# Rescheduling of the SSM pipeline step: ScalarE's reload DMAs, VectorE's output evacuation and TensorE's table matmuls

A Trainium2 kernel in raw Bass, reviewed for correctness before it was run.

## The reference

~~~python
import math
import jax, jax.numpy as jnp
from jax import lax
import numpy as np
D_MODEL = 1024
BATCH = 1
SEQ = 512
DEPTH = 1
DEC_BATCH = 1
DEC_SEQ = 64
PAST_LEN = 512
CHUNK = 64
SSM_WIDTH = D_MODEL
SSM_GROUP = 16
SSM_GROUPS = SSM_WIDTH // SSM_GROUP
SSM_STATE = 64
N_HEADS = 16
HEAD_DIM = 64
N_KV_HEADS = 4
Q_PER_KV = N_HEADS // N_KV_HEADS
ATT_WIDTH = N_HEADS * HEAD_DIM
KV_WIDTH = N_KV_HEADS * HEAD_DIM
WINDOW = 128
WIN_CHUNKS = WINDOW // CHUNK
N_MEM = 256
X_HEADS = 4
X_HEAD_DIM = D_MODEL // X_HEADS
X_WIDTH = X_HEADS * X_HEAD_DIM
D_FF = 4 * D_MODEL
EPS = 1e-6
NEG_INF = -1e30
OFF_Q = SSM_WIDTH
OFF_K = OFF_Q + ATT_WIDTH
OFF_V = OFF_K + KV_WIDTH
OFF_GS = OFF_V + KV_WIDTH
OFF_GA = OFF_GS + D_MODEL
IN_WIDTH = OFF_GA + D_MODEL
kernel_name = "hybrid_s5_swa_streaming_step"
def rmsnorm(x, g):
    x32 = x.astype(jnp.float32)
    y = x32 * lax.rsqrt(jnp.mean(x32 * x32, axis=-1, keepdims=True) + EPS) * g.astype(jnp.float32)
    return y.astype(x.dtype)
def cmul(ar, ai, br, bi):
    return ar * br - ai * bi, ar * bi + ai * br
def alibi_slopes():
    h = jnp.arange(1, N_HEADS + 1, dtype=jnp.float32)
    return jnp.exp2(-8.0 * h / N_HEADS)
def ssm_discretize(a_re, a_im, log_dt, b_re, b_im):
    dt = jnp.exp(log_dt.astype(jnp.float32))[:, None]
    ar = a_re.astype(jnp.float32)
    ai = a_im.astype(jnp.float32)
    mag = jnp.exp(dt * ar)
    abar_re = mag * jnp.cos(dt * ai)
    abar_im = mag * jnp.sin(dt * ai)
    den = ar * ar + ai * ai
    nr = abar_re - 1.0
    ni = abar_im
    f_re = (nr * ar + ni * ai) / den
    f_im = (ni * ar - nr * ai) / den
    br = b_re.astype(jnp.float32)
    bi = b_im.astype(jnp.float32)
    bbar_re, bbar_im = cmul(f_re[..., None], f_im[..., None], br, bi)
    return abar_re, abar_im, bbar_re, bbar_im
def scan_combine(e1, e2):
    a1r, a1i, b1r, b1i = e1
    a2r, a2i, b2r, b2i = e2
    ar, ai = cmul(a2r, a2i, a1r, a1i)
    br, bi = cmul(a2r, a2i, b1r, b1i)
    return ar, ai, br + b2r, bi + b2i
def ssm_block(u, h_re, h_im, disc, c_re, c_im):
    abar_re, abar_im, bbar_re, bbar_im = disc
    bsz, length = u.shape[0], u.shape[1]
    ug = u.reshape(bsz, length, SSM_GROUPS, SSM_GROUP)
    bu_re = jnp.einsum('blgk,gpk->blgp', ug, bbar_re)
    bu_im = jnp.einsum('blgk,gpk->blgp', ug, bbar_im)
    ah_re, ah_im = cmul(abar_re, abar_im, h_re, h_im)
    bu_re = bu_re.at[:, 0].add(ah_re)
    bu_im = bu_im.at[:, 0].add(ah_im)
    a_re = jnp.broadcast_to(abar_re, bu_re.shape)
    a_im = jnp.broadcast_to(abar_im, bu_im.shape)
    _, _, s_re, s_im = lax.associative_scan(scan_combine, (a_re, a_im, bu_re, bu_im), axis=1)
    y = (jnp.einsum('blgp,gkp->blgk', s_re, c_re.astype(jnp.float32))
         - jnp.einsum('blgp,gkp->blgk', s_im, c_im.astype(jnp.float32)))
    return y.reshape(bsz, length, SSM_WIDTH), s_re[:, -1], s_im[:, -1]
def ssm_prompt(u, disc, c_re, c_im):
    bsz, length = u.shape[0], u.shape[1]
    n_chunks = length // CHUNK
    ub = u.reshape(bsz, n_chunks, CHUNK, SSM_WIDTH).transpose(1, 0, 2, 3)
    h0 = jnp.zeros((bsz, SSM_GROUPS, SSM_STATE), jnp.float32)
    def step(carry, u_blk):
        y_blk, hr, hi = ssm_block(u_blk, carry[0], carry[1], disc, c_re, c_im)
        return (hr, hi), y_blk
    (h_re, h_im), y = lax.scan(step, (h0, h0), ub)
    return y.transpose(1, 0, 2, 3).reshape(bsz, length, SSM_WIDTH), h_re, h_im
def band_attention(q, k, v, key_valid, sinks):
    nq, ns = q.shape[2], k.shape[2]
    scores = jnp.einsum('bnqkrd,bnskd->bnkrqs', q, k).astype(jnp.float32) * (HEAD_DIM ** -0.5)
    dist = jnp.abs(WINDOW + jnp.arange(nq)[:, None] - jnp.arange(ns)[None, :]).astype(jnp.float32)
    slopes = alibi_slopes().reshape(N_KV_HEADS, Q_PER_KV)[:, :, None, None]
    scores = scores - slopes * dist
    scores = jnp.where(key_valid[None, :, None, None, None, :], scores, NEG_INF)
    sink = sinks.astype(jnp.float32).reshape(N_KV_HEADS, Q_PER_KV)[:, :, None, None]
    m = jnp.maximum(jnp.max(scores, axis=-1, keepdims=True), sink)
    p = jnp.exp(scores - m)
    denom = jnp.sum(p, axis=-1, keepdims=True) + jnp.exp(sink - m)
    probs = (p / denom).astype(v.dtype)
    return jnp.einsum('bnkrqs,bnskd->bnqkrd', probs, v)
def swa_prompt(q, k, v, sinks):
    bsz, length = q.shape[0], q.shape[1]
    n_chunks = length // CHUNK
    qb = q.reshape(bsz, n_chunks, CHUNK, N_KV_HEADS, Q_PER_KV, HEAD_DIM)
    def band(t):
        tp = jnp.pad(t, ((0, 0), (WINDOW, 0), (0, 0), (0, 0)))
        blocks = tp.reshape(bsz, n_chunks + WIN_CHUNKS, CHUNK, N_KV_HEADS, HEAD_DIM)
        return jnp.concatenate([blocks[:, w:w + n_chunks] for w in range(WIN_CHUNKS + 1)], axis=2)
    key_pos = jnp.arange(n_chunks)[:, None] * CHUNK - WINDOW + jnp.arange(WINDOW + CHUNK)[None, :]
    out = band_attention(qb, band(k), band(v), key_pos >= 0, sinks)
    return out.reshape(bsz, length, ATT_WIDTH), k[:, -WINDOW:], v[:, -WINDOW:]
def swa_sample(q, k, v, cache_k, cache_v, sinks):
    bsz, nq = q.shape[0], q.shape[1]
    kk = jnp.concatenate([cache_k, k], axis=1)
    vv = jnp.concatenate([cache_v, v], axis=1)
    qb = q.reshape(bsz, 1, nq, N_KV_HEADS, Q_PER_KV, HEAD_DIM)
    valid = jnp.ones((1, WINDOW + nq), dtype=bool)
    out = band_attention(qb, kk[:, None], vv[:, None], valid, sinks)
    return out.reshape(bsz, nq, ATT_WIDTH), kk[:, -WINDOW:], vv[:, -WINDOW:]
def cross_attention(h, mk, mv, w_xq, w_xo):
    bsz, length = h.shape[0], h.shape[1]
    q = (h @ w_xq).reshape(bsz, length, X_HEADS, X_HEAD_DIM)
    s = jnp.einsum('blhd,bmhd->bhlm', q, mk).astype(jnp.float32) * (X_HEAD_DIM ** -0.5)
    p = jax.nn.softmax(s, axis=-1).astype(mv.dtype)
    o = jnp.einsum('bhlm,bmhd->blhd', p, mv).reshape(bsz, length, X_WIDTH)
    return o @ w_xo
def layer_forward(x, lp, mem_kv, ssm_h, win_kv):
    bsz, length = x.shape[0], x.shape[1]
    h = rmsnorm(x, lp['norm_mix_pre'])
    z = h @ lp['w_in']
    u, q, k, v, g_s, g_a = jnp.split(z, [OFF_Q, OFF_K, OFF_V, OFF_GS, OFF_GA], axis=-1)
    q = q.reshape(bsz, length, N_HEADS, HEAD_DIM)
    k = k.reshape(bsz, length, N_KV_HEADS, HEAD_DIM)
    v = v.reshape(bsz, length, N_KV_HEADS, HEAD_DIM)
    disc = ssm_discretize(lp['ssm_a_re'], lp['ssm_a_im'], lp['ssm_log_dt'], lp['ssm_b_re'], lp['ssm_b_im'])
    u32 = u.astype(jnp.float32)
    if ssm_h is None:
        y_ssm, h_re, h_im = ssm_prompt(u32, disc, lp['ssm_c_re'], lp['ssm_c_im'])
        att, win_k, win_v = swa_prompt(q, k, v, lp['attn_sinks'])
    else:
        y_ssm, h_re, h_im = ssm_block(u32, ssm_h[0], ssm_h[1], disc, lp['ssm_c_re'], lp['ssm_c_im'])
        att, win_k, win_v = swa_sample(q, k, v, win_kv[0], win_kv[1], lp['attn_sinks'])
    y_ssm = jax.nn.gelu(y_ssm + lp['ssm_d'].astype(jnp.float32) * u32)
    y_ssm = (y_ssm * jax.nn.sigmoid(y_ssm @ lp['w_glu'])).astype(x.dtype)
    mixed = jax.nn.sigmoid(g_s) * (y_ssm @ lp['p_ssm']) + jax.nn.sigmoid(g_a) * (att @ lp['p_att'])
    x = x + rmsnorm(mixed @ lp['w_out'], lp['norm_mix_post'])
    h = rmsnorm(x, lp['norm_x_pre'])
    x = x + rmsnorm(cross_attention(h, mem_kv[0], mem_kv[1], lp['w_xq'], lp['w_xo']), lp['norm_x_post'])
    h = rmsnorm(x, lp['norm_ff_pre'])
    x = x + rmsnorm(jnp.square(jax.nn.relu(h @ lp['w_ff1'])) @ lp['w_ff2'], lp['norm_ff_post'])
    return x, (win_k, win_v, h_re, h_im)
def setup_inputs(seed: int = 0) -> dict:
    key = jax.random.key(seed)
    ks = iter(jax.random.split(key, 48))
    f32 = jnp.float32
    def nrm(shape, scale):
        return jax.random.normal(next(ks), shape, f32) * scale
    def gain():
        return 1.0 + nrm((DEPTH, D_MODEL), 0.05)
    a_im = jnp.pi * jnp.arange(SSM_STATE, dtype=f32)
    return {
        'x_prompt': nrm((BATCH, SEQ, D_MODEL), 1.0),
        'x_sample': nrm((DEC_BATCH, DEC_SEQ, D_MODEL), 1.0),
        'mem_prompt': nrm((BATCH, N_MEM, D_MODEL), 1.0),
        'cache_win_k': nrm((DEPTH, DEC_BATCH, WINDOW, N_KV_HEADS, HEAD_DIM), 1.0),
        'cache_win_v': nrm((DEPTH, DEC_BATCH, WINDOW, N_KV_HEADS, HEAD_DIM), 1.0),
        'state_ssm_re': nrm((DEPTH, DEC_BATCH, SSM_GROUPS, SSM_STATE), 0.3),
        'state_ssm_im': nrm((DEPTH, DEC_BATCH, SSM_GROUPS, SSM_STATE), 0.3),
        'cache_mem_k': nrm((DEPTH, DEC_BATCH, N_MEM, X_HEADS, X_HEAD_DIM), 1.0),
        'cache_mem_v': nrm((DEPTH, DEC_BATCH, N_MEM, X_HEADS, X_HEAD_DIM), 1.0),
        'norm_mix_pre': gain(),
        'norm_mix_post': gain(),
        'w_in': nrm((DEPTH, D_MODEL, IN_WIDTH), D_MODEL ** -0.5),
        'ssm_a_re': -0.5 + nrm((DEPTH, SSM_GROUPS, SSM_STATE), 0.01),
        'ssm_a_im': a_im + nrm((DEPTH, SSM_GROUPS, SSM_STATE), 0.01),
        'ssm_log_dt': jax.random.uniform(next(ks), (DEPTH, SSM_GROUPS), f32, math.log(1e-3), math.log(1e-1)),
        'ssm_b_re': nrm((DEPTH, SSM_GROUPS, SSM_STATE, SSM_GROUP), (2 * SSM_GROUP) ** -0.5),
        'ssm_b_im': nrm((DEPTH, SSM_GROUPS, SSM_STATE, SSM_GROUP), (2 * SSM_GROUP) ** -0.5),
        'ssm_c_re': nrm((DEPTH, SSM_GROUPS, SSM_GROUP, SSM_STATE), SSM_STATE ** -0.5),
        'ssm_c_im': nrm((DEPTH, SSM_GROUPS, SSM_GROUP, SSM_STATE), SSM_STATE ** -0.5),
        'ssm_d': nrm((DEPTH, SSM_WIDTH), 1.0),
        'w_glu': nrm((DEPTH, SSM_WIDTH, SSM_WIDTH), SSM_WIDTH ** -0.5),
        'attn_sinks': nrm((DEPTH, N_HEADS), 0.5),
        'p_ssm': nrm((DEPTH, SSM_WIDTH, D_MODEL), SSM_WIDTH ** -0.5),
        'p_att': nrm((DEPTH, ATT_WIDTH, D_MODEL), ATT_WIDTH ** -0.5),
        'w_out': nrm((DEPTH, D_MODEL, D_MODEL), D_MODEL ** -0.5),
        'norm_x_pre': gain(),
        'norm_x_post': gain(),
        'norm_mem': gain(),
        'w_xq': nrm((DEPTH, D_MODEL, X_WIDTH), D_MODEL ** -0.5),
        'w_xk': nrm((DEPTH, D_MODEL, X_WIDTH), D_MODEL ** -0.5),
        'w_xv': nrm((DEPTH, D_MODEL, X_WIDTH), D_MODEL ** -0.5),
        'w_xo': nrm((DEPTH, X_WIDTH, D_MODEL), X_WIDTH ** -0.5),
        'norm_ff_pre': gain(),
        'norm_ff_post': gain(),
        'w_ff1': nrm((DEPTH, D_MODEL, D_FF), D_MODEL ** -0.5),
        'w_ff2': nrm((DEPTH, D_FF, D_MODEL), D_FF ** -0.5),
    }
def reference(x_prompt, x_sample, mem_prompt, cache_win_k, cache_win_v, state_ssm_re, state_ssm_im,
              cache_mem_k, cache_mem_v, norm_mix_pre, norm_mix_post, w_in, ssm_a_re, ssm_a_im, ssm_log_dt,
              ssm_b_re, ssm_b_im, ssm_c_re, ssm_c_im, ssm_d, w_glu, attn_sinks, p_ssm, p_att, w_out,
              norm_x_pre, norm_x_post, norm_mem, w_xq, w_xk, w_xv, w_xo, norm_ff_pre, norm_ff_post,
              w_ff1, w_ff2):
    params = dict(norm_mix_pre=norm_mix_pre, norm_mix_post=norm_mix_post, w_in=w_in,
                  ssm_a_re=ssm_a_re, ssm_a_im=ssm_a_im, ssm_log_dt=ssm_log_dt, ssm_b_re=ssm_b_re,
                  ssm_b_im=ssm_b_im, ssm_c_re=ssm_c_re, ssm_c_im=ssm_c_im, ssm_d=ssm_d, w_glu=w_glu,
                  attn_sinks=attn_sinks, p_ssm=p_ssm, p_att=p_att, w_out=w_out,
                  norm_x_pre=norm_x_pre, norm_x_post=norm_x_post, norm_mem=norm_mem,
                  w_xq=w_xq, w_xk=w_xk, w_xv=w_xv, w_xo=w_xo,
                  norm_ff_pre=norm_ff_pre, norm_ff_post=norm_ff_post, w_ff1=w_ff1, w_ff2=w_ff2)
    bp = mem_prompt.shape[0]
    xp, xs = x_prompt, x_sample
    wkp, wvp, srp, sip, mkp, mvp = [], [], [], [], [], []
    wks, wvs, srs, sis = [], [], [], []
    for l in range(DEPTH):
        lp = {name: arr[l] for name, arr in params.items()}
        mm = rmsnorm(mem_prompt, lp['norm_mem'])
        mk = (mm @ lp['w_xk']).reshape(bp, N_MEM, X_HEADS, X_HEAD_DIM)
        mv = (mm @ lp['w_xv']).reshape(bp, N_MEM, X_HEADS, X_HEAD_DIM)
        xp, (k_p, v_p, hr_p, hi_p) = layer_forward(xp, lp, (mk, mv), None, None)
        ssm_h = (state_ssm_re[l].astype(jnp.float32), state_ssm_im[l].astype(jnp.float32))
        xs, (k_s, v_s, hr_s, hi_s) = layer_forward(xs, lp, (cache_mem_k[l], cache_mem_v[l]), ssm_h,
                                                  (cache_win_k[l], cache_win_v[l]))
        wkp.append(k_p); wvp.append(v_p); srp.append(hr_p); sip.append(hi_p)
        mkp.append(mk); mvp.append(mv)
        wks.append(k_s); wvs.append(v_s); srs.append(hr_s); sis.append(hi_s)
    y_prompt, y_sample = xp, xs
    win_k_prompt = jnp.stack(wkp)
    win_v_prompt = jnp.stack(wvp)
    ssm_re_prompt = jnp.stack(srp)
    ssm_im_prompt = jnp.stack(sip)
    mem_k_prompt = jnp.stack(mkp)
    mem_v_prompt = jnp.stack(mvp)
    win_k_sample = jnp.stack(wks)
    win_v_sample = jnp.stack(wvs)
    ssm_re_sample = jnp.stack(srs)
    ssm_im_sample = jnp.stack(sis)
    return (y_prompt, y_sample, win_k_prompt, win_v_prompt, ssm_re_prompt, ssm_im_prompt,
            mem_k_prompt, mem_v_prompt, win_k_sample, win_v_sample, ssm_re_sample, ssm_im_sample)
_drawn_inputs = setup_inputs
def setup_inputs(seed=0):
    import zlib
    import numpy as np
    out = dict(_drawn_inputs(seed))
    spreads = {}
    factors = {'ssm_a_re': 54.385, 'attn_sinks': 6.217}
    for name, (base, spread) in spreads.items():
        noise = np.random.default_rng([zlib.crc32(name.encode()), seed]).standard_normal(out[name].shape)
        drawn = base * np.exp(spread * noise) if base else spread * noise
        out[name] = __import__('jax').numpy.asarray(drawn.astype(out[name].dtype))
    for name, factor in factors.items():
        out[name] = (out[name] * factor).astype(out[name].dtype)
    return out
~~~

## The kernel before

This version passed the check below.

Parts that the change does not touch are left out, as marked.

~~~python
import math
from contextlib import ExitStack
import concourse.bass as bass
from concourse import mybir
F32 = mybir.dt.float32
F32R = mybir.dt.float32r
I32 = mybir.dt.int32
ACT = mybir.ActivationFunctionType
ALU = mybir.AluOpType
AX = mybir.AxisListType
P = 128
D = 1024
KT = D // P
TP, TS = 512, 64
TT = TP + TS
HT = TT // 2
EPS = 1e-6
NMEM = 256
CH = 64
NKV, HD = 4, 64
KV = NKV * HD
PAIRS = 32
SB = 4
NB = TT // SB
NBP = TP // SB
PB = 4
MAGIC = 1.5 * 2.0 ** 23
TWO_PI = 2 * math.pi
# ... lines 29 to 31 left out
T_Z, T_PATT, T_GLU, T_PSSM, T_WOUT = 0, 36, 44, 52, 60
T_XK, T_XV, T_XQ, T_XO, T_FF = 68, 76, 84, 92, 100
QUARTERS = 4
T_END = T_FF + 16 * QUARTERS
AHEAD = 3
SSM_SLABS = {m: list(range(12 + 3 * m, 15 + 3 * m)) for m in range(8)}
G_MIX_PRE, G_MIX_POST, G_X_PRE, G_X_POST, G_MEM, G_FF_PRE, G_FF_POST, G_D = range(8)
VEC_ROWS = ("norm_mix_pre", "norm_mix_post", "norm_x_pre", "norm_x_post", "norm_mem", "norm_ff_pre", "norm_ff_post",
# ... lines 40 to 54 left out
def build(nc, a):
    ds = bass.ds
    ctx = ExitStack()
    with ctx:
        def at(off, name, shape, dt=F32):
            with ExitStack() as s:
                if off:
                    s.enter_context(nc.sbuf_tensor(f"below_{name}", [P, off // 4], F32))
                return s.enter_context(nc.sbuf_tensor(name, shape, dt))
# ... lines 64 to 129 left out
        braw = at(off[0], "braw", [PAIRS, 2, P, 16])
        rot = nxt("rot", [P, 4, PB, NB])
        hs = nxt("hs", [P, 2, PB, NB + 1])
        er, ei = ([nxt(f"{n}0", [P, PB, NB])] for n in ("er", "ei"))
        turns = nxt("turns", [P, PB, NB])
        assert off[0] <= S0 + 52700, off[0] - S0
# ... lines 136 to 138 left out
        toep.append(nxt("toep1", [P, P]))
        for n, l in (("rho", rho), ("er", er), ("ei", ei)):
            l.append(nxt(f"{n}1", [P, PB, NB]))
        assert off[0] <= A0
# ... lines 143 to 221 left out
        gp = ctx.enter_context(nc.psum_tensor("gp", [P, 4, 512], F32))
        sp_ = ctx.enter_context(nc.psum_tensor("sp", [P, 4, 512], F32))
        gates = nc.dram_tensor("gates_scratch", (16, P, TT), F32).ap()
        u_away = nc.dram_tensor("u_scratch", (8, P, TT), F32).ap()
        t_away = nc.dram_tensor("t_scratch", (8, P, P), F32).ap()
        x2_away = nc.dram_tensor("x2_scratch", (P, 4, D), F32).ap()
# ... lines 228 to 240 left out
        def sem(name):
            return ctx.enter_context(nc.semaphore(name))
# ... lines 243 to 391 left out
        UNITS = ("h", 0, 1, 2, 3)
        FF2_BANK = ({"h": gp[:, 0, :], 0: sp_[:, 0, :], 1: sp_[:, 1, :], 2: sp_[:, 2, :], 3: sp_[:, 3, :]},
                    {"h": gp[:, 0, :], 0: gp[:, 1, :], 1: gp[:, 2, :], 2: gp[:, 3, :], 3: sp_[:, 0, :]})
        ROWS = (0, 1, "h", 2, 3)
        FIRST_HALF = {"h": gp[:, 0, :], 0: gp[:, 1, :], 1: gp[:, 2, :], 2: gp[:, 3, :], 3: sp_[:, 0, :]}
        OUT_BANK = ((FIRST_HALF, {0: sp_[:, 1, :], 1: sp_[:, 2, :], "h": sp_[:, 3, :], 2: gp[:, 2, :], 3: gp[:, 3, :]}),
                    (FIRST_HALF, {0: sp_[:, 1, :], 1: sp_[:, 2, :], "h": sp_[:, 3, :], 2: gp[:, 0, :], 3: gp[:, 1, :]}))
        T_OUT = (T_WOUT, T_XO)
        TURN_BANK = (sp_[:, 2:4], sp_[:, 2:4], sp_[:, 2:4], gp[:, 0:2])
        MIX_BANK = (gp[:, 0:2], sp_[:, 2:4], sp_[:, 0:2], sp_[:, 2:4])
        KV_BANK = [[gp[:, 2 * (n % 2) + m, :] for m in range(2)] for n in range(4)]
        FIRST = (gp[:, 2], gp[:, 3], gp[:, 0], gp[:, 1])
        SECOND = (sp_[:, 2], sp_[:, 3], sp_[:, 0], sp_[:, 1])
        PATT_BANK = [(gp[:, j, 0:256], sp_[:, j, 0:320]) for j in range(4)] + \
                    [(gp[:, 2 * (j % 2), 0:256], gp[:, 2 * (j % 2) + 1, 0:320]) for j in range(4)]
        ROW_BANKS = ({0: sp_[:, 0:2], 1: sp_[:, 0:2], "h": sp_[:, 2:4], 2: sp_[:, 0:2], 3: sp_[:, 2:4]},
                     {0: sp_[:, 0:2], 1: sp_[:, 2:4], "h": sp_[:, 0:2], 2: sp_[:, 2:4], 3: sp_[:, 0:2]})
        FF1_PAIR = [[None, None, None, None, "g1", "g0", "s", "g1"]] + [["s", "g0", "g1", "s", "g0", "g1", "s", "g1"]] * 3
        PAIR = {"g0": gp[:, 0:2], "g1": gp[:, 2:4], "s": sp_[:, 2:4]}
# ... lines 411 to 418 left out
        PRODUCTS = ("RA0", "T2", "T1", "RA1", "T3", "RB1", "T4")
        OPERANDS = ("T2", "T1", "RA", "T3", "RB1", "T4")
# ... lines 421 to 443 left out
        PAIR_BANK = ((sp_[:, 2, 0:HT], sp_[:, 3, 0:HT], sp_[:, 1, 0:HT], gp[:, 0, 0:HT]),
# ... lines 445 to 469 left out
        N_RAW = 16
        ACT_BEFORE = {T_Z: 0, T_PATT: 36, T_GLU: 36, T_PSSM: 44, T_XK: 44, T_XQ: 52}
        DVE_BEFORE = {T_Z: 0, T_PATT: 0, T_GLU: 8, T_PSSM: 8, T_WOUT: 16, T_XK: 16, T_XQ: 16, T_XO: 24, T_FF: 24}
# ... lines 473 to 777 left out
        def _(act):
# ... lines 779 to 864 left out
                                             scale=thl[:, i, PB * m + j:PB * m + j + 1])
                last.then_inc(turns_ready, 1)
            def trig(m):
                act.wait_ge(earg_ready, m + 1)
                if m >= 2:
                    act.wait_ge(h_ready, m - 1)
                for j in range(PB):
                    s_.activation(rho[m % 2][:, j, :], cmask[:], ACT.Copy, scale=thl[:, 2, PB * m + j:PB * m + j + 1])
                seq(s_.activation(earg[:, 1], earg[:, 0], ACT.Abs))
                s_.activation(er[m % 2][:].rearrange("p j c -> p (j c)"), earg[:, 1], ACT.Sin, scale=-TWO_PI, bias=halfpi[:, 0:1])
                s_.activation(earg[:, 1], earg[:, 1], ACT.Sin, scale=-math.pi, bias=halfpi[:, 0:1])
                s_.activation(earg[:, 0], earg[:, 0], ACT.Sin, scale=math.pi).then_inc(trig_ready, 1)
            for t in range(8):
                split_h(t + AHEAD, t + AHEAD)
                if t == 0:
                    evac_z(0, 0)
                    evac_z(1, 1)
                    act.wait_ge(st_ps, 1)
                    s_.activation(dz[:, 0:5, :], sp_[:, 3, 0:160].rearrange("p (i r) -> p i r", i=5), ACT.Copy).then_inc(st_cp, 1)
                    act.wait_ge(g_ps, 1)
                    s_.activation(gains[:], sp_[:, 2, 0:64], ACT.Copy).then_inc(g_cp, 1)
                if t == 1:
                    act.wait_ge(st_ps, 2)
                    for c in range(2):
                        for q in range(2):
                            src = sp_[0:64, 2 * c + q, :].rearrange("p (r g k) -> p g r k", g=2, k=16)
                            for h in range(2):
                                last = s_.activation(ctab[64 * h:64 * h + 64, c, 16 * q:16 * q + 16, :], src[:, h], ACT.Copy)
                    last.then_inc(st_cp, 1)
                    act.wait_ge(st_cp, 2)
                    s_.activation(dz[:, 5], dz[:, 2], ACT.Exp).then_inc(disc_a, 1)
                if t == 2:
                    act.wait_ge(st_ps, 3)
                    s_.activation(btab[:].rearrange("p c k r -> p c (k r)"), sp_[:, 0:2, :], ACT.Copy).then_inc(st_cp, 1)
                    act.wait_ge(disc_v, 1)
                    s_.activation(dz[:, 10], dz[:, 6], ACT.Exp)
                    s_.activation(thl[:, 2], dz[:, 6], ACT.Exp, scale=4.0)
                    s_.activation(dz[:, 11], dz[:, 8], ACT.Sin, scale=0.5)
                    s_.activation(dz[:, 12], dz[:, 9], ACT.Sin, scale=-0.5, bias=halfpi[:, 0:1]).then_inc(disc_a, 1)
                if t >= 2:
                    evac_z(t, t)
                    act.wait_ge(evac_act, t + 1)
                    act.dma_start(u_away[t], z[:, t, :]).then_inc(away_stored, 16)
                if t in (2, 3):
                    act.dma_start(u_away[t - 2], z[:, t - 2, :]).then_inc(away_stored, 16)
                if t == 4:
                    whole_turns(0)
                if t == 5:
                    trig(0)
            whole_turns(1)
            def turned_loads(m):
                if m:
                    act.wait_ge(y_ps, m)
                act.wait_ge(away_stored, 16 * (8 + m + 1))
                for s in range(SB):
                    r = slice(32 * s, 32 * s + 32)
                    u = u_away[m, :, s * NB:(s + 1) * NB].rearrange("(j r) c -> r j c", r=32)
                    act.dma_start(u2x[r], u[:, 0:3]).then_inc(turned_loaded, 16)
                    act.dma_start(u2y[r], u[:, 3]).then_inc(turned_loaded, 16)
                    act.dma_start(t2[r, :, 32 * s:P], t_away[m, :, 0:P - 32 * s].rearrange("(j r) k -> r j k", r=32)).then_inc(turned_loaded, 16)
            def xt_copy(m):
                act.wait_ge(tab_ps, m + 1)
                s_.activation(xt[:].rearrange("p c (a s) q -> p (c a) (s q)", a=2), sp_[:, :, 0:2 * P], ACT.Copy).then_inc(xtab_cp, 1)
                if m >= 2:
                    act.wait_ge(away_stored, 16 * (8 + m))
                s_.activation(toep[m % 2][:].rearrange("p (b c) -> p b c", b=2), sp_[:, 0:2, T0:T0 + 64], ACT.Copy).then_inc(toep_cp, 1)
                if m:
                    turned_loads(m - 1)
                act.wait_ge(toep_cp, m + 1)
                act.dma_start(t_away[m], toep[m % 2][:]).then_inc(away_stored, 16)
            def evac_gate(t, j, n):
                act.wait_ge(gemm_done, t + 1)
                if not isinstance(n, int) or n >= 2:
                    act.wait_ge(gate_stored[j % 2], 8 * (n - j % 2))
                s_.activation(halves(sq[:, j % 2]), result(j), ACT.Copy).then_inc(evac_act, 1)
                act.wait_ge(evac_act, t + 1)
                act.dma_start(gates[ds(n, 1)].rearrange("o p c -> p (o c)"), sq[:, j % 2]).then_inc(gate_stored[j % 2], 16)
            def z_out(t):
                if t < 20:
                    evac_z(t, t)
                else:
                    evac_gate(t, t, t - 20)
            def ssm_step(m):
                for i, t in enumerate(SSM_SLABS[m]):
                    split_h(t + AHEAD, t + AHEAD)
                    if i == 1:
                        if m < 6:
                            products(m + 2)
                        xt_copy(m + 1)
                    z_out(t)
                    if i == 0 and m < 6:
                        whole_turns(m + 2)
                if m < 6:
                    trig(m + 2)
            for t in range(8, 12):
                split_h(t + AHEAD, t + AHEAD)
                z_out(t)
                if t == 9:
                    xt_copy(0)
            trig(1)
            for m in range(7):
                ssm_step(m)
            def values(i):
                s_.activation(vp[:, 2 * i:2 * i + 2, :], sp_[:, 2 * (i % 2):2 * (i % 2) + 2, 0:KV], ACT.Copy)
            def by_half(ap):
                return ap.rearrange("p (h c) -> p h c", h=2)
            a35, b35, c35 = SSM_SLABS[7]
            split_h(a35 + AHEAD, a35 + AHEAD)
            z_out(a35)
            turned_loads(7)
            split_h(b35 + AHEAD, b35 + AHEAD)
            act.wait_ge(va_ps, 1)
            act.wait_ge(kx_ready, 2)
            act.wait_ge(h_ready, 8)
            values(0)
            values(1)
            s_.activation(by_half(kout[:, 0, :]), sp_[:, 0:2, KV:KV + P], ACT.Copy)
            s_.activation(ks[:, :, 0:128], sp_[:, 2:4, KV:KV + P], ACT.Copy).then_inc(va_cp, 1)
            z_out(b35)
            s_.activation(ks[:, :, 128:192], z[:, 16:18, TP:TT], ACT.Copy).then_inc(va_cp, 1)
            act.wait_ge(va_ps, 2)
            values(2)
            values(3)
            s_.activation(by_half(vp[:, 8, :]), sp_[:, 0:2, KV:KV + P], ACT.Copy)
            s_.activation(by_half(kout[0:TS, 1, :]), sp_[0:TS, 2:4, KV:KV + P], ACT.Copy)
            s_.activation(fout[:], sp_[0:PAIRS, :, KV + P:512], ACT.Copy).then_inc(va_cp, 1)
            split_h(c35 + AHEAD, c35 + AHEAD)
            z_out(c35)
            def soften(n, b, c0, half):
                if half == 0:
                    act.wait_ge(m_ready, n + 1)
                for i in range(4 * half, 4 * half + 4):
                    row = sc[b][:, i, :] if c0 < 128 else sc[b][:, i, 0:64] if i % 2 else sc[b][:, i, 128:192]
                    last = s_.activation(row, row, ACT.Exp, bias=negm[:, b, i:i + 1],
                                         accum_out=den[:, b, i:i + 1])
                if half:
                    last.then_inc(p_ready, 1)
                    s_.activation(esink[:, b, :], esink[:, b, :], ACT.Exp).then_inc(es_ready, 1)
            def band_step(n, b, wide=True, c0=0):
                for h in range(2):
                    if wide:
                        act.wait_ge(pt_ps, 2 * n + h + 1)
                        s_.activation(pta[b][:, 4 * h:4 * h + 4, :],
                                      sp_[:, 0, :].rearrange("p (i c) -> p i c", i=4), ACT.Copy).then_inc(pta_cp, 1)
                    if c0 is not None:
                        soften(n + 1, 1 - b, c0, h)
                act.wait_ge(inv_ps, n + 1)
                if not isinstance(n, int) or n:
                    act.wait_ge(att_done, n)
                s_.activation(inv[:].rearrange("p r c -> p (r c)"), sp_[:, 3, :], ACT.Copy).then_inc(inv_cp, 1)
            for half in range(2):
                soften(0, 0, 128, half)
            band_step(0, 0, wide=False, c0=64)
            band_step(1, 1)
            with act.Fori(1, 3) as i:
                for b in range(2):
                    band_step(2 * i + b, b)
            def early_h(half):
                act.wait_ge(att_done, 4)
# ... lines 1024 to 1331 left out
        def _(dve):
# ... lines 1333 to 1425 left out
                    tt(d(20), d(11), d(12), ALU.mult)
                    v.memset(pw[:, 0, 0, :], 1.0)
                    v.memset(pw[:, 1, 0, :], 0.0)
                    tt(pw[:, 0, 1, :], d(10), d(19), ALU.mult)
                    seq(v.scalar_tensor_tensor(pw[:, 1, 1, :], d(20), 2.0, d(10), ALU.mult, ALU.mult))
                    for n in range(2, 5):
                        tt(d(21), pw[:, 0, 1, :], pw[:, 0, n - 1, :], ALU.mult)
                        tt(d(22), pw[:, 1, 1, :], pw[:, 1, n - 1, :], ALU.mult)
                        tt(pw[:, 0, n, :], d(21), d(22), ALU.subtract)
                        tt(d(21), pw[:, 0, 1, :], pw[:, 1, n - 1, :], ALU.mult)
                        tt(d(22), pw[:, 1, 1, :], pw[:, 0, n - 1, :], ALU.mult)
                        tt(pw[:, 1, n, :], d(21), d(22), ALU.add)
                    seq(v.tensor_scalar(npwi[:], pw[:, 1], -1.0, None, ALU.mult))
                if t == 4:
                    seq(v.tensor_scalar(d(23), pw[:, 0, 1, :], 1.0, None, ALU.subtract))
                    tt(d(21), d(23), d(0), ALU.mult)
                    tt(d(22), pw[:, 1, 1, :], d(1), ALU.mult)
                    tt(d(24), d(21), d(22), ALU.add)
                    tt(d(24), d(24), d(16), ALU.mult)
                    tt(d(21), pw[:, 1, 1, :], d(0), ALU.mult)
                    tt(d(22), d(23), d(1), ALU.mult)
                    tt(d(25), d(21), d(22), ALU.subtract)
                    tt(d(25), d(25), d(16), ALU.mult)
                    for s in range(SB):
                        n = SB - 1 - s
                        tt(d(21), pw[:, 0, n, :], d(24), ALU.mult)
                        tt(d(22), pw[:, 1, n, :], d(25), ALU.mult)
                        tt(fb[:, 0, s, :], d(21), d(22), ALU.subtract)
                        tt(d(21), pw[:, 0, n, :], d(25), ALU.mult)
                        tt(d(22), pw[:, 1, n, :], d(24), ALU.mult)
                        tt(fb[:, 1, s, :], d(21), d(22), ALU.add)
                    seq(v.tensor_copy(init[:], dz[:, 3:5, :]))
                    tt(d(21), pw[:, 0, 4, :], init[:, 0], ALU.mult)
                    tt(d(22), pw[:, 1, 4, :], init[:, 1], ALU.mult)
                    tt(a4init[:, 0], d(21), d(22), ALU.subtract)
                    tt(d(21), pw[:, 0, 4, :], init[:, 1], ALU.mult)
                    tt(d(22), pw[:, 1, 4, :], init[:, 0], ALU.mult)
                    v.tensor_tensor(a4init[:, 1], d(21), d(22), ALU.add).then_inc(coef_ready, 1)
                    dve.wait_ge(st_ps, 3)
                    v.memset(hs[:, :, :, 0:1], 0.0).then_inc(y_evac, 1)
            def b4(ap, m):
                return ap[:, ds(PB * m, PB)].unsqueeze(2)
            def turn_in(m):
                dve.wait_ge(v_ps, m + 1)
                dve.wait_ge(e_ready, m + 1)
                vr, vi = v_slot
                e_r, e_i = er[m % 2][:], ei[m % 2][:]
                r = [rot[:, i] for i in range(4)]
                v.tensor_tensor(r[0], vr, e_r, ALU.mult)
                v.scalar_tensor_tensor(r[1], vi, 2.0, e_i, ALU.mult, ALU.mult)
                v.tensor_tensor(r[2], vi, e_r, ALU.mult)
                v.scalar_tensor_tensor(r[3], vr, 2.0, e_i, ALU.mult, ALU.mult).then_inc(v_read, 1)
                dve.wait_ge(v_read, m + 1)
                v.tensor_tensor(r[0], r[0], r[1], ALU.add)
                seq(v.tensor_tensor(r[2], r[2], r[3], ALU.subtract))
                for i, c in ((0, 0), (2, 1)):
                    w = rot[:, i, :, NBP:NBP + 1]
                    last = v.tensor_tensor(w, w, b4(a4init[:, c], m), ALU.add)
                seq(last)
            def scan_and_turn(m):
                b = m % 2
                sh = "p j c -> p (j c)"
                v.tensor_tensor_scan(rot[:, 1].rearrange(sh), rho[b][:].rearrange(sh), rot[:, 0].rearrange(sh), 0.0,
                                     ALU.mult, ALU.add)
                seq(v.tensor_tensor_scan(rot[:, 3].rearrange(sh), rho[b][:].rearrange(sh), rot[:, 2].rearrange(sh), 0.0,
                                         ALU.mult, ALU.add))
                v.tensor_tensor(rot[:, 0], rot[:, 1], er[b][:], ALU.mult)
                if m:
                    y_out(m - 1)
                seq(v.scalar_tensor_tensor(rot[:, 2], rot[:, 3], 2.0, ei[b][:], ALU.mult, ALU.mult))
                v.tensor_tensor(hs[:, 0, :, 1:NB + 1], rot[:, 0], rot[:, 2], ALU.subtract)
                v.scalar_tensor_tensor(rot[:, 1], rot[:, 1], 2.0, ei[b][:], ALU.mult, ALU.mult)
                seq(v.tensor_tensor(rot[:, 3], rot[:, 3], er[b][:], ALU.mult))
                seq(v.tensor_tensor(hs[:, 1, :, 1:NB + 1], rot[:, 1], rot[:, 3], ALU.add))
                v.tensor_copy(fin[:, :, PB * m:PB * m + PB, 0:1], hs[:, :, :, NBP:NBP + 1])
                seq(v.tensor_copy(fin[:, :, PB * m:PB * m + PB, 1:2], hs[:, :, :, NB:NB + 1]))
                v.tensor_copy(hs[:, :, :, NBP:NBP + 1], init[:, :, PB * m:PB * m + PB].unsqueeze(3)).then_inc(h_ready, 1)
            def y_out(m):
                dve.wait_ge(y_ps, m + 1)
                u = z[:, m, :].rearrange("p (s c) -> p s c", s=SB)
                v.scalar_tensor_tensor(u, u, gains[:, 8 * G_D + m:8 * G_D + m + 1], y_slot, ALU.mult, ALU.add).then_inc(y_evac, 1)
            def ssm_step(m):
                t0 = SSM_SLABS[m][0] + AHEAD
                turn_in(m)
                split_l(t0, t0)
                scan_and_turn(m)
                split_l(t0 + 1, t0 + 1)
                split_l(t0 + 2, t0 + 2)
            for t in range(8, 12):
                split_l(t + AHEAD, t + AHEAD)
            dve.wait_ge(dist_ready, 1)
            seq(v.scalar_tensor_tensor(dist[:], dist[:], -1.0, dist[:], ALU.mult, ALU.max))
            for m in range(8):
                ssm_step(m)
            seq(v.tensor_tensor(bias[:], dist[:].unsqueeze(1).broadcast_to([P, 8, 192]),
                                slope[:].unsqueeze(2).broadcast_to([P, 8, 192]), ALU.mult))
            dve.wait_ge(sink_loaded, 64)
            def score(n, b, c0, between=None):
                dve.wait_ge(s_ps, n + 1)
                if n >= 2:
                    dve.wait_ge(pt_ps, 2 * n - 3)
                if c0 == 64:
                    dve.wait_ge(sc_cleared, 1)
                if n:
                    dve.wait_ge(m_ready, n)
                def keys(i, k0, k1, place, least, most):
                    off = (i // 2 % 2) * 192
                    return v.tensor_tensor_reduce(sc[b][:, i, place:place + k1 - k0], gp[:, 2 * (i % 2) + i // 4, off + k0:off + k1],
                                                  bias[:, i, k0:k1], HD ** -0.5, least, ALU.add, ALU.max, most)
                for half in range(2):
                    if half:
                        last.then_inc(s_read, 1)
                    if half and between:
                        between()
                    even, odd = (4 * half, 4 * half + 2), (4 * half + 1, 4 * half + 3)
                    for i in odd:
                        last = keys(i, 128, 192, 0, sink[:, i:i + 1], (mstat if c0 < 128 else mxw)[:, i:i + 1])
                    if c0 < 128:
                        seq(last)
                    for i in even:
                        last = keys(i, c0, 192, c0, sink[:, i:i + 1], mxw[:, i:i + 1])
                    if c0 < 128:
                        for i in odd:
                            last = keys(i, c0, 128, 64 + c0, mstat[:, i:i + 1], mxw[:, i:i + 1])
                last.then_inc(s_read, 1)
                dve.wait_ge(s_read, 2 * n + 2)
                v.tensor_tensor(esink[:, b, :], sink[:], mxw[:], ALU.subtract)
                v.tensor_scalar(negm[:, b, :], mxw[:], -1.0, None, ALU.mult).then_inc(m_ready, 1)
            def early_l(half):
                dve.wait_ge(eh_ready, half + 1)
                v.tensor_tensor(early(aL, half), early_slabs(half), early(eH, half), ALU.subtract).then_inc(el_ready, 1)
            def band_step(n, b):
                def copy_narrow():
                    dve.wait_ge(pt_ps, 2 * n + 2)
                    v.tensor_copy(ptb[b][:].rearrange("p r c -> p (r c)"), sp_[:, 1, :]).then_inc(ptb_cp, 1)
                dve.wait_ge(es_ready, n + 1)
# ... lines 1562 to 1577 left out
            score(0, 0, 128)
            score(1, 1, 64, lambda: y_out(7))
            for n in range(9):
                band_step(n, n % 2)
# ... lines 1582 to 1943 left out
        def _(pe):
            mm = nc.tensor.matmul
            tr = nc.tensor.transpose
            def gemm(t, j, xh, xl, free, ready=None, cols=((0, HT), (HT, HT)), middle=None):
                pe.wait_ge(wl_done, t + 1)
                if free is not None:
                    pe.wait_ge(*free)
                s, b = j % 4, 2 * (j % 2)
                for k in range(KT):
                    if middle and k == middle[0]:
                        middle[1]()
                    if ready is not None:
                        pe.wait_ge(in_l, ready + k + 1)
# ... lines 1957 to 2006 left out
            first_slabs(1)
            def z_slab(t, j, ready=None, middle=None):
                free = (evac_act, 2 if t == 2 else t - 1)
                gemm(t, j, aH, aL, free, ready, ((0, 256), (256, 320)) if isinstance(t, int) and 8 <= t < 16 else ((0, HT), (HT, HT)), middle)
            for t in range(8):
                if t >= 2:
                    z_slab(t, t)
                if t == 0:
                    pe.wait_ge(vecs_loaded, 128)
# ... lines 2016 to 2029 left out
                if t == 2:
# ... lines 2031 to 2035 left out
                    last.then_inc(st_ps, 1)
            def table(m):
                pe.wait_ge(tab_ready, m + 1)
                if m == 0:
# ... lines 2040 to 2060 left out
                    for q in range(SB):
                        for j in range(PB):
                            r = slice(32 * j, 32 * j + 32)
                            last = mm(sp_[:, j, c * NB:(c + 1) * NB], xt[r, c, q, :], z[r, m, q * NB:(q + 1) * NB],
                                      start=(q == 0), stop=(q == SB - 1), tile_position=(32 * j, 0))
                last.then_inc(v_ps, 1)
            def y(q, j):
                return sp_[32 * j:32 * j + 32, q, Y0:Y0 + NB]
            def from_states(m, first):
                for q in range(SB):
                    for c in range(2):
                        for j in range(PB):
                            last = mm(y(q, j), zm[m % 3][:, c, j, q + 1, :], hs[:, c, j, 0:NB], start=(c == 0 and first),
                                      stop=(c == 1 and not first), tile_position=(0, 32 * j))
                return last
            def from_inputs(m, first):
                pe.wait_ge(turned_loaded, 16 * 12 * (m + 1))
                for q in range(SB):
                    for j in range(PB):
                        last = mm(y(q, j), t2[:, j, 32 * q:32 * q + 32], u2[j], start=first, stop=not first,
                                  tile_position=(0, 32 * j))
                return last
            def outputs(m):
                pe.wait_ge(h_ready, m + 1)
                pe.wait_ge(v_read, m + 2)
                pe.wait_ge(y_evac, m + 1)
                from_states(m, True)
                from_inputs(m, False).then_inc(y_ps, 1)
            z_slab(8, 0)
            z_slab(9, 1)
            table(0)
            z_slab(10, 2)
            z_slab(11, 3)
            inputs(0)
            def band_scores(n, b, c0, keys):
                pe.wait_ge(kx_ready, 4 if n == 8 else 2)
                for kv in range(4):
                    if n >= 1 and kv in (0, 2):
                        pe.wait_ge(s_read, 2 * n - 1 + kv // 2)
                    for par in range(2):
                        r = slice(64 * par, 64 * par + 64)
                        i = 4 * par + kv
                        last = mm(gp[:, i // 2, (i % 2) * 192 + c0:(i % 2) * 192 + 192],
                                  q4[r, kv, n], keys(kv, par)[r], start=True, stop=True)
                last.then_inc(s_ps, 1)
            def first_scores():
                pe.wait_ge(kx_ready, 2)
                keys = k_keys(0, 128)
                for par in range(2):
                    pe.wait_ge(evac_act, T_PATT - 1 + par)
                    for kv in range(4):
                        r = slice(64 * par, 64 * par + 64)
                        i = 4 * par + kv
                        last = mm(gp[:, i // 2, (i % 2) * 192 + 128:(i % 2) * 192 + 192], q4[r, kv, 0], keys(kv, par)[r],
                                  start=True, stop=True)
                last.then_inc(s_ps, 1)
            def k_keys(n, c0):
                c = slice(CH * n - 2 * CH + c0, CH * n + CH)
                return lambda kv, par: (z[:, 16 + kv // 2, c] if kv % 2 == par else kx[:, kv // 2, c])
            def sample_keys(kv, par):
                return (ks if kv % 2 == par else ksx)[:, kv // 2, :]
            def ssm_step(m):
                a, b, c = SSM_SLABS[m]
                z_slab(a, a)
                if m:
                    outputs(m - 1)
                z_slab(b, b, middle=(4, lambda: table(m + 1)))
                z_slab(c, c)
                inputs(m + 1)
            def first_turns():
                pe.wait_ge(v_read, 8)
                pe.wait_ge(y_evac, 8)
                pe.wait_ge(cache_loaded, 32)
                for i in range(4):
                    for h in range(2):
                        tr(sp_[:, i, h * P:(h + 1) * P], z[:, 18 + h, CH * i:CH * i + P], ident[:])
                for h in range(2):
                    tr(sp_[:, h, KV:KV + P], z[:, 16 + h, TP - P:TP], ident[:])
                    last = tr(sp_[:, 2 + h, KV:KV + P], ck[:, h * P:(h + 1) * P], ident[:])
                last.then_inc(va_ps, 1)
            def last_turns():
                pe.wait_ge(va_cp, 1)
                pe.wait_ge(h_ready, 8)
                for i in range(4):
                    for h in range(2):
                        tr(sp_[:, i, h * P:(h + 1) * P], z[:, 18 + h, CH * (4 + i):CH * (4 + i) + P], ident[:])
                for h in range(2):
                    tr(sp_[0:TS, h, KV:KV + P], z[:, 18 + h, TP:TT], ident[:])
                    tr(sp_[0:TS, 2 + h, KV:KV + P], z[:, 16 + h, TP:TT], ident[:])
                for w in range(2):
                    for c in range(2):
                        tr(sp_[0:PAIRS, 2 * w + c, KV + P:512], fin[:, c, :, w], ident[:])
                for h in range(2):
                    last = mm(sp_[TS:P, h, KV:KV + P], z[:, 18 + h, 0:CH], ident[:], start=True, stop=True, tile_position=(0, 64))
                last.then_inc(va_ps, 1)
            for m in range(7):
                ssm_step(m)
            z_slab(SSM_SLABS[7][0], SSM_SLABS[7][0])
            outputs(6)
            z_slab(SSM_SLABS[7][1], SSM_SLABS[7][1], middle=(4, first_turns))
            z_slab(SSM_SLABS[7][2], SSM_SLABS[7][2], middle=(1, last_turns))
            first_scores()
            pe.wait_ge(va_cp, 3)
            from_inputs(7, True)
            band_scores(1, 1, 64, k_keys(1, 64))
            from_states(7, False).then_inc(y_ps, 1)
            def spread_inverse(n, b):
                pe.wait_ge(rdenx_ready, n + 1)
                if n >= 1:
                    pe.wait_ge(att_done, n)
                for kv in range(4):
                    last = tr(sp_[:, 3, kv * P:(kv + 1) * P], rdenx[:, 2 * kv:2 * kv + 2, :].rearrange("p a d -> p (a d)"), ident[:])
                last.then_inc(inv_ps, 1)
            def keep_turning(count):
                for i in range(count):
                    mm(sp_[:, 3, 0:P], ones[:], ones[:], start=True, stop=True)
            def patt_half(j, h, part=slice(0, 2)):
                t = T_PATT + j
                c0, dst = ((0, PATT_BANK[j][0]), (256, PATT_BANK[j][1]))[h]
                xh, xl = ((eH, aL[:, :, 0:256]), (aH[:, :, 256:TT], aL[:, :, 256:TT]))[h]
                pe.wait_ge(wl_done, t + 1)
                pe.wait_ge(s_read, 18)
                for done, group in ((eh_ready if h == 0 else in_h, ((wH[j % 4], xh), (wL[j % 4], xh))),
                                    (el_ready if h == 0 else in_l, ((wH[j % 4], xl),)))[part]:
                    if j == 0 and h == 0:
                        pe.wait_ge(done, 2)
                    for k in range(KT):
                        if j == 0 and h == 1:
                            pe.wait_ge(done, IN_ATT + k + 1)
                        for w, y in group:
                            last = mm(dst, w[:, k, :], y[:, k, :], start=(k == 0 and w is wH[j % 4] and y is xh),
                                      stop=(k == KT - 1 and y is xl))
                if h:
# ... lines 2194 to 2236 left out
            def v_pair(n):
                return lambda c: vp[:, n, c]
            def v_one(n):
                return lambda c, par: vp[64:128, n - 1 if n else 8, c] if par else vp[0:64, n, c]
            pe.wait_ge(y_evac, 9)
            band_step(0, 0, False, None, v_one(0), lambda: band_scores(2, 0, 0, k_keys(2, 0)))
            band_step(1, 1, True, v_pair(8), v_one(1), lambda: band_scores(3, 1, 0, k_keys(3, 0)))
            for n in range(2, 6):
                band_step(n, n % 2, True, v_pair(n - 2), v_one(n),
                          lambda: band_scores(n + 2, n % 2, 0, k_keys(n + 2, 0)))
            band_step(6, 0, True, v_pair(4), v_one(6), lambda: band_scores(8, 0, 0, sample_keys))
            band_step(7, 1, True, v_pair(5), v_one(7), lambda: patt_half(0, 0, slice(0, 1)), lambda: patt_half(0, 0, slice(1, 2)))
            band_step(8, 0, True, lambda c: cv[:, c], v_one(8), lambda: patt_half(1, 0, slice(0, 1)), lambda: patt_half(1, 0, slice(1, 2)))
            patt_half(2, 0)
            patt_half(3, 0)
# ... lines 2252 to 2478 left out
            def first_ff1(j, h, ks=range(KT)):
# ... lines 2480 to 2482 left out
                if j == 0:
                    products.sort(key=lambda p: p[2] is bL)
                for n_done, (k, w, y) in enumerate(products):
                    if j == 0 and n_done == 2 * KT:
# ... lines 2487 to 2510 left out
            EV = DVE_BEFORE[T_FF]
# ... lines 2512 to 2612 left out
_INS = ["x_prompt", "x_sample", "mem_prompt", "cache_win_k", "cache_win_v", "state_ssm_re", "state_ssm_im",
# ... lines 2614 to 2617 left out
_OUTS = [("y_prompt", (1, 512, 1024)), ("y_sample", (1, 64, 1024)), ("win_k_prompt", (1, 1, 128, 4, 64)),
# ... lines 2619 to 2622 left out
def kernel(**inputs):
# ... lines 2624 to 2628 left out
    for name in _INS:
        arr = np.ascontiguousarray(inputs[name])
        arrays[f"in_{name}"] = arr
        aps[name] = nc.dram_tensor(f"in_{name}", arr.shape, mybir.dt.from_np(arr.dtype), kind="ExternalInput").ap()
    for name, shape in _OUTS:
        aps[name] = nc.dram_tensor(f"out_{name}", shape, F32, kind="ExternalOutput").ap()
# ... lines 2635 to 2638 left out
~~~

## The change

The change tightens the eight-step SSM pipeline that runs interleaved with the input-projection slabs. ScalarE now issues the turned reloads of `u_away` and `t_away` after it has evacuated the middle slab, so they no longer come ahead of the Toeplitz store and the slab evacuation. VectorE evacuates the previous step's output before it starts the first rotation product. TensorE places the next table one k-tile later inside the middle slab.

~~~diff
--- before.py
+++ after.py
@@ -927,10 +927,8 @@
                 s_.activation(xt[:].rearrange("p c (a s) q -> p (c a) (s q)", a=2), sp_[:, :, 0:2 * P], ACT.Copy).then_inc(xtab_cp, 1)
                 if m >= 2:
                     act.wait_ge(away_stored, 16 * (8 + m))
                 s_.activation(toep[m % 2][:].rearrange("p (b c) -> p b c", b=2), sp_[:, 0:2, T0:T0 + 64], ACT.Copy).then_inc(toep_cp, 1)
-                if m:
-                    turned_loads(m - 1)
                 act.wait_ge(toep_cp, m + 1)
                 act.dma_start(t_away[m], toep[m % 2][:]).then_inc(away_stored, 16)
             def evac_gate(t, j, n):
                 act.wait_ge(gemm_done, t + 1)
@@ -953,8 +951,10 @@
                         xt_copy(m + 1)
                     z_out(t)
                     if i == 0 and m < 6:
                         whole_turns(m + 2)
+                    if i == 1:
+                        turned_loads(m)
                 if m < 6:
                     trig(m + 2)
             for t in range(8, 12):
                 split_h(t + AHEAD, t + AHEAD)
@@ -1488,11 +1488,11 @@
                 v.tensor_tensor_scan(rot[:, 1].rearrange(sh), rho[b][:].rearrange(sh), rot[:, 0].rearrange(sh), 0.0,
                                      ALU.mult, ALU.add)
                 seq(v.tensor_tensor_scan(rot[:, 3].rearrange(sh), rho[b][:].rearrange(sh), rot[:, 2].rearrange(sh), 0.0,
                                          ALU.mult, ALU.add))
-                v.tensor_tensor(rot[:, 0], rot[:, 1], er[b][:], ALU.mult)
                 if m:
                     y_out(m - 1)
+                v.tensor_tensor(rot[:, 0], rot[:, 1], er[b][:], ALU.mult)
                 seq(v.scalar_tensor_tensor(rot[:, 2], rot[:, 3], 2.0, ei[b][:], ALU.mult, ALU.mult))
                 v.tensor_tensor(hs[:, 0, :, 1:NB + 1], rot[:, 0], rot[:, 2], ALU.subtract)
                 v.scalar_tensor_tensor(rot[:, 1], rot[:, 1], 2.0, ei[b][:], ALU.mult, ALU.mult)
                 seq(v.tensor_tensor(rot[:, 3], rot[:, 3], er[b][:], ALU.mult))
@@ -2123,9 +2123,9 @@
                 a, b, c = SSM_SLABS[m]
                 z_slab(a, a)
                 if m:
                     outputs(m - 1)
-                z_slab(b, b, middle=(4, lambda: table(m + 1)))
+                z_slab(b, b, middle=(5, lambda: table(m + 1)))
                 z_slab(c, c)
                 inputs(m + 1)
             def first_turns():
                 pe.wait_ge(v_read, 8)
~~~

## The check

The check is the build for the chip, then a run in the instruction-level simulator with its race detector on. The run must end, and the outputs must be finite and agree with the reference within bounds. The ways it can end:

A. it passes
B. a data race: two accesses to the same memory (SBUF, PSUM or DRAM) that nothing orders, a PSUM bank conflict among them
C. a semaphore race: a wait that different increments can meet, or an increment or clear that is not ordered with a wait and can change what the wait sees
D. deadlock or hang: instructions wait on each other for ever, whether the build finds the cycle, the simulator stops, or the run times out
E. NaN or inf turns up in an output or on the way
F. wrong values: finite, but they differ from the reference by more than the check allows
G. a read of memory that was never written or still holds another tile's data, or an access out of bounds
H. the build refuses the kernel: no space, an operand or instruction that the hardware rules do not allow, or a check of the builder such as low-precision accumulation
I. the chip stops the program with an error

## The review, before the run

**Order on ScalarE.** `turned_loads(m)` used to run inside `xt_copy(m + 1)`, before `act.dma_start(t_away[m], ...)`. It now runs after `xt_copy(m + 1)` and `z_out(t)`. One more store on `away_stored` is therefore already issued when `act.wait_ge(away_stored, 16 * (8 + m + 1))` executes.

**`away_stored`, counted.** Eight `u_away` stores give 128. `xt_copy(0)` at t == 9 issues `t_away[0]`, which brings the issued total to 144. Before the change, `turned_loads(0)` waited for 144 with exactly 144 issued.

- m = 0 now: `xt_copy(1)` runs first. Its guard `if m >= 2: act.wait_ge(away_stored, 16 * (8 + m))` is skipped, because its m is 1. `t_away[1]` is issued, so the total is 160, and then the wait asks for 144.
- No visible ScalarE wait before this point covers any of the first nine stores. The 144 can be made of some of `t_away[1]`'s sixteen increments while `t_away[0]`, or a `u_away` store, still lacks some.
- m = 1..6: the guard inside `xt_copy(m + 1)` waits for 16 * (9 + m) before `t_away[m + 1]` is issued. The later wait in `turned_loads(m)` is then already met by a unique set of increments.
- m = 7: 16 stores are issued and the wait is for 256, which is exact.

The Trainium skill's DMA page says that up to 16 engines post increments independently, that completion is not FIFO per issuing engine, and that two DMAs in flight on one semaphore can satisfy a wait early. Using the ACT queue for both stores is therefore no cure.

The old code follows this discipline. Its toep guard waits for every issued store, although only the store two back reads that buffer. `gate_stored` is split by parity.

**What hangs on that wait.** `turned_loads(0)` reads `u_away[0]` and `t_away[0]` from DRAM. In the code shown, the wait is also meant to order `u_away[0]`'s read of `z[:, 0, :]` before `y_out(0)` overwrites it, through `turned_loaded` and `y_ps`. In simulated time `t_away[0]` is probably long finished, so values would likely be right. A detector that judges order rather than timing has an ambiguous wait here.

**`u2x`, `u2y`, `t2` reuse.** `act.wait_ge(y_ps, m)` still covers `from_inputs(m - 1)`. Each step issues 12 loads against `16 * 12 * (m + 1)`, and the next batch follows `y_ps`, so this count is exact.

**Deadlock.** `z_out(b)` needs slab b's `gemm_done`, which TensorE reaches after `outputs(m - 1)`. The `y_ps` wait is then already met. `outputs(m)` comes in the next step after slab a, and ScalarE can issue its loads without it. No cycle was found.

**VectorE reorder.** `y_out(m - 1)` touches `z`, `gains` and `y_slot`, none of which is `rot`. The product into `rot[:, 0]` still follows the `seq` on the second scan. The adjacency of `rot[:, 0]` and `rot[:, 2]` already existed for m = 0. No signal moves across `y_out`, so any later VectorE signal that orders the PSUM reads still does. Safe.

**TensorE.** `middle=(5, ...)` stays within KT = 8. The order outputs, table, inputs is unchanged, and slab accumulation is in `gp` while the table is in `sp_`. Safe.

**Shapes, dtypes, numerics.** No instruction changes its operands, and arithmetic and initialisation are the same. NaN, bounds and build risks are small.

**Least trusted place.** `turned_loads(0)` after `xt_copy(1)` in `ssm_step(0)`: a wait for 144 with 160 issued and none of the first 144 awaited. The failure could also be reported as a DRAM race on `t_away[0]`, but the ambiguous semaphore is the more direct finding. It passes only if the checker treats one queue's completions as ordered, or judges only the observed timing.

A 0.17, B 0.09, C 0.68, D 0.02, E 0.01, F 0.01, G 0.01, H 0.005, I 0.005

Forecast: C

## The result

The version failed with a semaphore race.

~~~text
SemaphoreRace: Activation (I-1234) waits for semaphore $157 away_stored >= 144, which can be met by Activation (I-1099) (incremented it to 16), Activation (I-1100) (incremented it to 32), Activation (I-1107) (incremented it to 48), Activation (I-1108) (incremented it to 64), Activation (I-1115) (incremented it to 80), Activation (I-1129) (incremented it to 96), Activation (I-1146) (incremented it to 112), Activation (I-1153) (incremented it to 128), Activation (I-1177) (incremented it to 144) and also by Activation (I-1100) (incremented it to 32), Activation (I-1107) (incremented it to 48), Activation (I-1108) (incremented it to 64), Activation (I-1115) (incremented it to 80), Activation (I-1129) (incremented it to 96), Activation (I-1146) (incremented it to 112), Activation (I-1153) (incremented it to 128), Activation (I-1177) (incremented it to 144), Activation (I-1229) (incremented it to 160): on hardware the wait may pass after either.
~~~

## The repair

A later version passed the same check. Against the failing version:

~~~diff
--- before.py
+++ after.py
@@ -922,18 +922,19 @@
                     act.dma_start(u2x[r], u[:, 0:3]).then_inc(turned_loaded, 16)
                     act.dma_start(u2y[r], u[:, 3]).then_inc(turned_loaded, 16)
                     act.dma_start(t2[r, :, 32 * s:P], t_away[m, :, 0:P - 32 * s].rearrange("(j r) k -> r j k", r=32)).then_inc(turned_loaded, 16)
             def xt_copy(m):
                 act.wait_ge(tab_ps, m + 1)
                 s_.activation(xt[:].rearrange("p c (a s) q -> p (c a) (s q)", a=2), sp_[:, :, 0:2 * P], ACT.Copy).then_inc(xtab_cp, 1)
                 if m >= 2:
                     act.wait_ge(away_stored, 16 * (8 + m))
                 s_.activation(toep[m % 2][:].rearrange("p (b c) -> p b c", b=2), sp_[:, 0:2, T0:T0 + 64], ACT.Copy).then_inc(toep_cp, 1)
+            def store_toep(m):
                 act.wait_ge(toep_cp, m + 1)
                 act.dma_start(t_away[m], toep[m % 2][:]).then_inc(away_stored, 16)
             def evac_gate(t, j, n):
                 act.wait_ge(gemm_done, t + 1)
                 if not isinstance(n, int) or n >= 2:
                     act.wait_ge(gate_stored[j % 2], 8 * (n - j % 2))
                 s_.activation(halves(sq[:, j % 2]), result(j), ACT.Copy).then_inc(evac_act, 1)
                 act.wait_ge(evac_act, t + 1)
                 act.dma_start(gates[ds(n, 1)].rearrange("o p c -> p (o c)"), sq[:, j % 2]).then_inc(gate_stored[j % 2], 16)
@@ -948,25 +949,27 @@
                     if i == 1:
                         if m < 6:
                             products(m + 2)
                         xt_copy(m + 1)
                     z_out(t)
                     if i == 0 and m < 6:
                         whole_turns(m + 2)
                     if i == 1:
                         turned_loads(m)
+                        store_toep(m + 1)
                 if m < 6:
                     trig(m + 2)
             for t in range(8, 12):
                 split_h(t + AHEAD, t + AHEAD)
                 z_out(t)
                 if t == 9:
                     xt_copy(0)
+                    store_toep(0)
             trig(1)
             for m in range(7):
                 ssm_step(m)
             def values(i):
                 s_.activation(vp[:, 2 * i:2 * i + 2, :], sp_[:, 2 * (i % 2):2 * (i % 2) + 2, 0:KV], ACT.Copy)
             def by_half(ap):
                 return ap.rearrange("p (h c) -> p h c", h=2)
             a35, b35, c35 = SSM_SLABS[7]
             split_h(a35 + AHEAD, a35 + AHEAD)
~~~

## Which parts matter

Each of these was run through the same check:

- only the part of the repair at lines 931 to 931 (from `act.wait_ge(toep_cp, m + 1)`) of the failing version: deadlocked ("DeadlockException: Deadlock detected! / simulate(): machine quiescent with 7 timeline(s) still parked — deadlock: /   core 0 I-1230: parked on SemWait { wait: SyncWait { sync_type: semaphore, id: 157, ant_name: Some("away_stored"), wait_mode: sem_ge_imm, wait_value: Some(144), wait_reg: None }, receive_overhead_ns: 4 }")
- the repair without its part at lines 957 to 957 (from `if m < 6:`) of the failing version: deadlocked ("DeadlockException: Deadlock detected! / simulate(): machine quiescent with 9 timeline(s) still parked — deadlock: /   core 0 I-1289: parked on SemWait { wait: SyncWait { sync_type: semaphore, id: 157, ant_name: Some("away_stored"), wait_mode: sem_ge_imm, wait_value: Some(160), wait_reg: None }, receive_overhead_ns: 8 }")
- the repair without its part at lines 964 to 964 (from `trig(1)`) of the failing version: deadlocked ("DeadlockException: Deadlock detected! / simulate(): machine quiescent with 7 timeline(s) still parked — deadlock: /   core 0 I-1230: parked on SemWait { wait: SyncWait { sync_type: semaphore, id: 157, ant_name: Some("away_stored"), wait_mode: sem_ge_imm, wait_value: Some(144), wait_reg: None }, receive_overhead_ns: 4 }")

## Why

**The fault.** `turned_loads(m)` moved out of `xt_copy(m + 1)` to a point after it. In `ssm_step(0)` ScalarE now runs `xt_copy(1)`, which ends with `act.dma_start(t_away[m], toep[m % 2][:]).then_inc(away_stored, 16)`. It then runs `z_out(t)`, and only then `turned_loads(0)` with `act.wait_ge(away_stored, 16 * (8 + m + 1))`, a wait for 144.

**The count.** The loop over `t` issues eight `u_away` stores. At t == 2 the code issues `u_away[2]` and then `u_away[0]`, at t == 3 `u_away[3]` and `u_away[1]`, and then one store at each of t = 4 to 7. `xt_copy(0)` issues `t_away[0]` as the ninth, so 9 × 16 = 144. These match the nine instructions of the message's first set, I-1099 to I-1177 in code order. `xt_copy(1)` adds the tenth, I-1229, which makes 160.

The wait therefore asks for nine stores out of ten issued. The guard that could have collected the first nine, `if m >= 2:` before `act.wait_ge(away_stored, 16 * (8 + m))`, is skipped in `xt_copy(1)`. The second set in the message drops I-1099, which by this count is `u_away[2]`, and adds I-1229. That the earliest store can be the missing one shows that the checker does not take issue order on one queue for completion order.

Only m = 0 is exposed. For m = 1 to 6, the guard in `xt_copy(m + 1)` waits for 16 * (9 + m) with 9 + m stores issued, before the next one goes out. For m = 7, sixteen stores are issued and 256 is awaited.

**The repair.** It splits the store into `store_toep` and calls `store_toep(m + 1)` after `turned_loads(m)`. At the wait in `turned_loads(m)`, 9 + m stores are issued and 16 * (9 + m) is awaited, so one set alone can meet it. The order of the work itself changes, so this is a cure and does not merely quiet the check. The guards in `xt_copy` stay exact: `xt_copy(2)` asks for 160 with ten stores issued.

**The runs of parts.** The repair's parts only work together.

- With `def store_toep(m):` alone, nothing calls the store. `away_stored` stops at 128 and `turned_loads(0)` parks at 144.
- Without `store_toep(0)`, `turned_loads(0)` precedes `store_toep(1)` in ScalarE's order. The count is again 128, and the wait holds back the store behind it.
- Without `store_toep(m + 1)`, 144 is reached and never 160. The guard of `xt_copy(2)` comes before `turned_loads(1)` in code order, so it is the wait that parks.

These deadlocks come from missing stores and say nothing more about the race.

**What has nothing to do with it.** The moved `y_out(m - 1)` and `middle=(5, ...)` stay in the version that passed. So does the place of `turned_loads(m)` after `z_out(t)`. The repair changed nothing but the store's place relative to the wait.

**A smaller repair, not run.** Changing the guard to `if m >= 1:` makes `xt_copy(1)` wait for 144 while exactly nine stores are issued, after which the wait in `turned_loads(0)` is already met.

**Not settled.** No run shows a stale read. The message prints one alternative set, and in that set the missing store is not one that `turned_loads(0)` reads.

## On a chip

It could do harm: the Trainium skill's DMA page says that DMAs in flight on one semaphore can fill each other's count, so the wait could pass before `u_away[0]` or `t_away[0]` has landed and the reloads could fetch stale DRAM. How likely that is was not shown; those stores are issued well before `t_away[1]`, so the window may rarely open.

## The review in hindsight

The review named the cause and the letter. The step that decided it was the count for m = 0: "Its guard `if m >= 2: act.wait_ge(away_stored, 16 * (8 + m))` is skipped, because its m is 1. `t_away[1]` is issued, so the total is 160, and then the wait asks for 144." It then closed m = 1 to 6 by the same guard and m = 7 by an exact count, which leaves the single place that the tool reported.

It allowed for "`t_away[0]`, or a `u_away` store" being the late one, and the tool's second set lacks a `u_away` store. It also refused to take the shared ACT queue for an order among completions, on which the forecast of C over A turned. Its clearance of the VectorE and TensorE moves is borne out by the repaired version, which keeps both. No real flaw was found.

## What to carry to other kernels

When a wait on a DMA semaphore moves later past another DMA that increments the same semaphore, recount at the wait: the value awaited should equal 16 times the DMAs on that semaphore that can have been issued by then, or an earlier wait must already have collected the ones it asks for. Do the first trips separately, since a guard such as `if m >= 2:` may cover every trip but those. Issue order on one queue does not make the count unambiguous. When a store is split into its own function, every call must be placed, the one before the loop included, or a later wait that counts the missing store may never be met.
